# Forward pass of hybrid-attention layers with mixers, projections and feed-forward blocks

A Trainium2 kernel in raw Bass, and a series of changes to it. Each change is traced through the code, then its result is given.

The kernel keeps a 256 by 2048 activation in `X` and runs `first` for two layers, then `second` and `ffn` for two layers, each ending in a residual add into `X`. Python helpers append instructions to one queue per engine; `emit` makes a compute instruction raise its engine's `done` semaphore by one unless `inc` is false, and `hold` turns the tokens passed as `w` into semaphore waits. Weights are loaded into `RAW` and split by the Scalar and Vector engines into the float32r parts `WH` and `WL` for the projections, whose results are read through `pset`, `prow` or `ptile`. The mixers are generators that `pump` advances between projections; they take PSUM banks 4 to 7 in rotation from `bank()`, and `leave` records the token after which a bank is free. Regions of the arena `AR` are reused from stage to stage, with `barrier()` and explicit tokens ordering the reuse.

## The inputs

The reference program's inputs, by name, type and shape:

~~~text
x: float32 [1, 256, 2048]
positions: int32 [1, 256]
norm_w: float32 [2, 2048]
w_in: float32 [2, 2048, 6668]
q_norm_w: float32 [2, 64]
k_norm_w: float32 [2, 64]
sinks: float32 [2, 12]
b_conv_w: float32 [2, 31, 512]
b_conv_b: float32 [2, 512]
b_ln_w: float32 [2, 512]
b_ln_b: float32 [2, 512]
b_pw_w: float32 [2, 512, 512]
b_pw_b: float32 [2, 512]
c_conv_w: float32 [2, 4, 2304]
c_a_log: float32 [2, 6]
c_dt_bias: float32 [2, 6]
c_onorm_w: float32 [2, 128]
w_out: float32 [2, 2048, 2048]
ln1_g_2: float32 [2, 2048]
w_in_2: float32 [2, 2048, 6176]
diff_lambda_2: float32 [2, 4, 64]
rel_bias_2: float32 [32, 8]
gla_gate_w_2: float32 [2, 2, 16, 256]
gla_gate_b_2: float32 [2, 2, 256]
ret_decay_logit_2: float32 [2, 2, 4]
head_gain_2: float32 [2, 2048]
w_o_2: float32 [2, 2048, 2048]
ln2_g_2: float32 [2, 2048]
w_up_2: float32 [2, 2048, 11264]
conv_w_2: float32 [2, 3, 11264]
conv_b_2: float32 [2, 11264]
w_down_2: float32 [2, 5632, 2048]
final_g_2: float32 [2048]
~~~

## The kernel

This version passes the check below. Parts that the changes do not touch are left out, as marked.

~~~python
from contextlib import ExitStack
import math
import numpy as np
import concourse.bass as bass
from concourse import mybir
F32 = mybir.dt.float32
F32R = mybir.dt.float32r
I32 = mybir.dt.int32
ACT = mybir.ActivationFunctionType
ALU = mybir.AluOpType
AX = mybir.AxisListType
MUL, ADD, SUB, MAX, MIN, GE = ALU.mult, ALU.add, ALU.subtract, ALU.max, ALU.min, ALU.is_ge
D, T, IN1, IN2, DFF = 2048, 256, 6668, 6176, 5632
NEG = -1.0e30
LEVELS = (1, 2, 4, 8, 16, 32, 64)
NRAW, NW = 4, 3
KP = 2
def shape_constants():
    f = np.float32
    j = np.arange(128)[:, None]
    i = np.arange(128)[None, :]
    c1 = [np.eye(128), (j <= i) * 1.0, np.where(i >= j, 0.0, NEG)]
# ... lines 23 to 44 left out
    cos = np.tile(np.cos(ang.astype(np.float64)), (4, 1))
    sin = np.tile(np.sin(ang.astype(np.float64)), (4, 1))
    rot = np.zeros((128, 128))
    for c in range(128):
        if c % 64 < 32:
            rot[c + 32, c] = -1.0
        else:
            rot[c - 32, c] = 1.0
    c3 = np.concatenate([r, np.maximum(r, 0), np.maximum(-r, 0), cos, sin, rot], axis=1).astype(f)
    rel = np.arange(-255, 256)
    n = np.abs(rel)
    nf = np.maximum(n, 1).astype(f)
    large = 8 + (np.log(nf / f(8)) / f(math.log(16)) * f(8)).astype(np.int32)
    bucket = np.where(rel > 0, 16, 0) + np.where(n < 8, n, np.minimum(large, 15))
    hot = np.zeros((32, 512), f)
    hot[bucket, np.arange(511)] = 1.0
    return {"c1": c1, "c2": c2, "c3": c3, "c4": hot}
def program(nc, a, out):
    with ExitStack() as ctx:
        def sb(name, shape, dt=F32):
            return ctx.enter_context(nc.sbuf_tensor(name, shape, dt))
        def sem(name):
            return ctx.enter_context(nc.semaphore(name))
        names = ["PE", "ACT", "DVE", "POOL", "SP"]
# ... lines 69 to 74 left out
        def hold(eng, w):
# ... lines 76 to 84 left out
            for k, v in flat.items():
                if passed[eng].get(k, 0) < v:
                    passed[eng][k] = v
                    s = done[k] if isinstance(k, str) else semv[k]
                    queue[eng].append((waiter[eng].wait_ge, (s, v), {}, None))
        def emit(eng, fn, args, kw, w, inc=True):
            hold(eng, w)
            if inc:
                count[eng] += 1
                queue[eng].append((fn, args, kw, (done[eng], 1)))
                return (eng, count[eng])
            queue[eng].append((fn, args, kw, None))
            return None
        def V(fn, *args, w=None, **kw):
            return emit("DVE", fn, args, kw, [w])
        def S(fn, *args, w=None, **kw):
            return emit("ACT", fn, args, kw, [w])
        def G_(fn, *args, w=None, **kw):
            return emit("POOL", fn, args, kw, [w])
        def MM(o, l, r, start, stop, w=None, inc=True, sg=False):
            return emit("PE", nc.tensor.matmul, (o, l, r),
                        dict(start=start, stop=stop, skip_group_check=sg), [w], inc)
        def TR(o, i, w=None, inc=True):
            return emit("PE", nc.tensor.transpose, (o, i, ident), {}, [w], inc)
        sem_n = [0]
        def dma_sem(name):
            sem_n[0] += 1
            semv[sem_n[0]] = sem(name)
            count[sem_n[0]] = 0
            return sem_n[0]
        def dma(eng, dst, src, s, w=None, **kw):
            fn = {"SP": nc.sync, "POOL": nc.gpsimd, "ACT": nc.scalar}[eng].dma_start
            hold(eng, [w])
            count[s] += 16
            queue[eng].append((fn, (dst, src), kw, (semv[s], 16)))
            return (s, count[s])
        def last(*engs):
            return [(e, count[e]) for e in engs if count[e]]
        act, dv = nc.scalar.activation, nc.vector
        tt, ts, stt, cp = dv.tensor_tensor, dv.tensor_scalar, dv.scalar_tensor_tensor, dv.tensor_copy
        red, rcp, pred = dv.tensor_reduce, dv.reciprocal, dv.copy_predicated
        X = sb("X", [128, 2, D])
# ... lines 127 to 130 left out
        RAW = sb("RAW", [128, NRAW, KP * 512])
        WH = sb("WH", [128, NW, KP * 512], F32R)
        WL = sb("WL", [128, NW, KP * 512], F32R)
        GT = sb("GT", [128, 16, 256])
        AR = sb("AR", [128, 17408])
        SM = sb("SM", [128, 768])
        C1 = sb("C1", [128, 1552])
        PRM = sb("PRM", [128, 1264])
        PB = sb("PB", [128, 1024])
        ONES = sb("ONES", [128, 128])
        PS = ctx.enter_context(nc.psum_tensor("PS", [128, 8, 512], F32))
        scr = nc.dram_tensor("bias_scratch", [8, 128, 512], F32, kind="Internal")
        ident = C1[:, 0:128]
        UINC = C1[:, 128:256]
        MINC = C1[:, 256:384]
        MS = [C1[:, 384 + 128 * n:512 + 128 * n] for n in range(7)]
        MATT = C1[:, 1280:1536]
        MCAU = C1[:, 1408:1536]
        INVF = C1[:, 1536:1544]
        EPS = C1[:, 1544:1545]
        def ar(o, *shape):
            n = int(np.prod(shape))
            v = AR[:, o:o + n]
            if len(shape) == 2:
                v = v.rearrange("p (a b) -> p a b", b=shape[1])
            elif len(shape) == 3:
                v = v.rearrange("p (a b c) -> p a b c", b=shape[1], c=shape[2])
            return v
        def flat(v):
            return v.rearrange("p a b -> p (a b)")
        mb = {"at": 0, "free": {4: None, 5: None, 6: None, 7: None}}
        def bank():
            b = 4 + mb["at"] % 4
            mb["at"] += 1
            return b, mb["free"][b]
        def leave(b, tok):
            mb["free"][b] = tok
        plan = []
        jobs = {}
        def add_job(name, mat, segs, kt0, kts):
            width = sum(s[1] for s in segs)
            ids = []
            for k in range(0, kts, KP):
                ids.append(len(plan))
                plan.append((mat, segs, width, kt0 + k))
            jobs[name] = (ids, width, kts)
# ... lines 177 to 210 left out
        def raw_view(j):
            return RAW[:, j % NRAW, 0:KP * plan[j][2]]
# ... lines 213 to 224 left out
        def split_to(upto):
            while st["split"] < min(upto, len(plan)):
                j = st["split"]
                feed(j + NRAW)
                n = KP * plan[j][2]
                r, h, lo = raw_view(j), WH[:, j % NW, 0:n], WL[:, j % NW, 0:n]
                th = S(act, h, r, ACT.Copy, w=[raw_tok[j], w_free[j % NW]])
                tl = V(tt, lo, r, h.bitcast(F32), SUB, w=[th, raw_tok[j], w_free[j % NW]])
                w_tok[j] = [th, tl]
                raw_free[j % NRAW] = [th, tl]
                st["split"] += 1
                feed(j + NRAW + 1)
        gens = []
        def pump():
            for g in list(gens):
                try:
                    next(g)
                except StopIteration:
                    gens.remove(g)
        def drain(which=None):
            while gens if which is None else which in gens:
                pump()
# ... lines 247 to 280 left out
        def gdone(s, tok):
            gset["free"][s] = tok
            pump()
        def pset(s):
            return PS[:, 2 * s:2 * s + 2, :]
        def prow(s):
            return pset(s).rearrange("p b n -> p (b n)")
        def ptile(s, c):
            return PS[:, 2 * s + c // 2, 256 * (c % 2):256 * (c % 2) + 256]
# ... lines 290 to 298 left out
        POS = SM[:, 760:762]
# ... lines 300 to 302 left out
        def rowload(src, n):
            o = pbo[0]
            pbo[0] += n
            dma("ACT", PB[:, o:o + n], src.rearrange("(o n) -> o n", o=1).broadcast_to([128, n]), s_c)
            return PB[:, o:o + n]
        QW = [rowload(a["q_norm_w"][l], 64) for l in range(2)]
        KW = [rowload(a["k_norm_w"][l], 64) for l in range(2)]
        SK = [rowload(a["sinks"][l], 12) for l in range(2)]
        ALG = [rowload(a["c_a_log"][l], 6) for l in range(2)]
        DTB = [rowload(a["c_dt_bias"][l], 6) for l in range(2)]
        LAMP = [rowload(a["diff_lambda_2"][l].rearrange("a b -> (a b)"), 256) for l in range(2)]
        RDL = [rowload(a["ret_decay_logit_2"][l].rearrange("a b -> (a b)"), 8) for l in range(2)]
        ROPE = PB[:, 860:892]
# ... lines 316 to 318 left out
        def add_rows(key, src2d):
            col[key] = sum(r[1] for r in rows)
            rows.append((src2d, src2d.shape[0]))
        def chan(v):
            return v.rearrange("(c p) -> c p", p=128)
# ... lines 324 to 361 left out
        def P(key, c=0, n=1):
            return PRM[:, col[key] + c:col[key] + c + n]
# ... lines 364 to 368 left out
        PF = SM[:, 0:2]
# ... lines 370 to 372 left out
            t0 = V(ts, ang[:, 8 * t:8 * t + 8], INVF, PF[:, t:t + 1], None, MUL, w=[t0, tcon])
        kq = SM[:, 24:40]
        t0 = V(ts, kq, ang, float(np.float32(1 / (2 * math.pi))), None, MUL, w=t0)
        t0 = V(ts, kq, kq, 12582912.0, None, ADD, w=t0)
        t0 = V(ts, kq, kq, -12582912.0, None, ADD, w=t0)
        c_a = 6.28125
        c_b = float(np.uint32(int(np.float32(2 * math.pi - c_a).view(np.uint32)) & 0xFFFFF000).view(np.float32))
        c_c = float(np.float32(2 * math.pi - c_a - c_b))
        for c in (c_a, c_b, c_c):
            t0 = V(stt, ang, kq, -c, ang, MUL, ADD, w=t0)
        lim = 3.1415925
        t0 = V(ts, ang, ang, lim, -lim, MIN, MAX, w=t0)
        SINT, COST = ROPE[:, 0:16], ROPE[:, 16:32]
        ab = SM[:, 40:56]
        t1 = S(act, SINT, ang, ACT.Sin, w=t0)
        t1 = S(act, ab, ang, ACT.Abs, w=t1)
        t2 = V(ts, ab, ab, -1.0, float(np.float32(math.pi / 2)), MUL, ADD, w=t1)
        trope = S(act, COST, ab, ACT.Sin, w=t2)
        HOT = AR[0:32, 4096:4608]
        RB = AR[0:32, 4608:4616]
        s_h = dma_sem("hot")
        dma("ACT", HOT, a["c4"], s_h)
        thot = dma("ACT", RB, a["rel_bias_2"], s_h)
        s_scr = dma_sem("scratch")
        tscr = None
        for h in range(8):
            b, fr = bank()
            tm = MM(PS[:, b, :], RB[:, h:h + 1].broadcast_to([32, 128]), HOT, True, True, w=[thot, fr])
            tc_ = V(cp, AR[:, 5120 + 512 * h:5632 + 512 * h], PS[:, b, :], w=tm)
            leave(b, tc_)
            tscr = dma("ACT", scr[h], AR[:, 5120 + 512 * h:5632 + 512 * h], s_scr, w=tc_)
        ready_all = [tcon, tp, te, to, trope, tscr, tx]
        s_misc = dma_sem("misc")
        def barrier():
            w = last("PE", "ACT", "DVE")
            for e in ("PE", "ACT", "DVE"):
                hold(e, [x for x in w])
        def rsqrt_into(dst, src, scale, w, post=-0.5):
            t = S(act, dst, src, ACT.Ln, bias=EPS, scale=scale, w=[w, te])
            return S(act, dst, dst, ACT.Exp, scale=post, w=t), t
        def two(v):
            return v.rearrange("p (a b) -> p a b", b=256)
        def make_h(key, xready):
            XN = ar(0, 2, D)
            ss = SM[:, 64:66]
            ta = []
            for t in range(2):
                ta.append(S(act, XN[:, t, :], X[:, t, :], ACT.Square, accum_out=ss[:, t:t + 1], w=xready))
            tr, _ = rsqrt_into(ss, ss, 1.0 / D, ta)
            tn = []
            for t in range(2):
                tn.append(V(ts, XN[:, t, :], X[:, t, :], ss[:, t:t + 1], None, MUL, w=[tr, ta]))
            split = [None] * 8
            for kp in range(8):
                b, fr = bank()
                for k in range(2):
                    for t in range(2):
                        c = 2 * kp + k
                        tk = TR(PS[:, b, 256 * k + 128 * t:256 * k + 128 * t + 128], XN[:, t, 128 * c:128 * c + 128],
                                w=[tn[t], fr], inc=(k == 1 and t == 1))
                H = ar(4096 + 512 * (kp % 3), 2, 256)
                w2 = P(key, 2 * kp, 2).unsqueeze(2).broadcast_to([128, 2, 256])
                th = V(tt, H, two(PS[:, b, :]), w2, MUL, w=[tk, split[kp - 3] if kp >= 3 else None])
                leave(b, th)
                split[kp] = split2(H, Ah[:, 2 * kp:2 * kp + 2, :], Al[:, 2 * kp:2 * kp + 2, :], th)
            return Ah, Al, split
        def split2(src, hi, lo, w):
            t1 = S(act, hi, src, ACT.Copy, w=w)
            t2 = V(tt, lo, src, hi.bitcast(F32), SUB, w=[t1, w])
            return [t1, t2]
        thg = {"free": None}
        def gate(s, tok, dst, o, n, THG):
            src = prow(s)[:, o:o + n]
            t1 = S(act, THG[:, 0:n], src, ACT.Tanh, scale=0.5, w=[tok, thg["free"]])
            t2 = V(stt, dst, THG[:, 0:n], 1.0, src, ADD, MUL, w=t1)
            thg["free"] = t2
            return t2
        def col_sums(rhs, w):
            b, fr = bank()
            return b, MM(PS[:, b, 0:rhs.shape[1]], ONES[:, :], rhs, True, True, w=[w, fr])
        def head_norm(b, n, tok, O, SQ, tiles, gains, gated, factor, ofree):
            w = 256 * n
            t1 = S(act, O[:, 0:w], PS[:, b, 0:w], ACT.Copy, w=[tok, ofree])
            leave(b, t1)
            t2 = S(act, SQ[:, 0:w], O[:, 0:w], ACT.Square, w=[t1])
            yield
            b2, tm = col_sums(SQ[:, 0:w], t2)
            yield
            t3 = S(act, SQ[:, 0:w], PS[:, b2, 0:w], ACT.Ln, bias=EPS, scale=1.0 / 128, w=tm)
            leave(b2, t3)
            t4 = S(act, SQ[:, 0:w], SQ[:, 0:w], ACT.Exp, scale=-0.5, w=t3)
            t5 = V(tt, O[:, 0:w], O[:, 0:w], SQ[:, 0:w], MUL, w=t4)
            res = []
            for i, (tile, gain) in enumerate(zip(tiles, gains)):
                o = O[:, 256 * i:256 * i + 256]
                if gated:
                    res.append(V(stt, GT[:, tile, :], o, gain, GT[:, tile, :], MUL, MUL, w=[t5, gated]))
                else:
                    res.append(V(ts, GT[:, tile, :], o, gain, factor, MUL, MUL, w=[t5]))
            return res
        def softplus(z, e, u, c, n_w, out_):
            t = S(act, e, z, ACT.Abs, w=n_w)
            t = S(act, e, e, ACT.Exp, scale=-1.0, w=t)
            t = V(ts, u, e, 1.0, None, ADD, w=t)
            t = V(ts, c, u, -1.0, None, ADD, w=t)
            t = V(tt, c, e, c, SUB, w=t)
            tl = S(act, e, u, ACT.Ln, w=t)
            t = V(rcp, u, u, w=tl)
            t = V(tt, c, c, u, MUL, w=t)
            t = V(tt, c, c, e, ADD, w=[t, tl])
            return V(stt, out_, z, 0.0, c, MAX, ADD, w=t)
        def project(l, tag, ready):
            split = []
            for k in range(8):
                split.append(split2(GT[:, 2 * k:2 * k + 2, :], Ah[:, 2 * k:2 * k + 2, :], Al[:, 2 * k:2 * k + 2, :], ready))
            res = []
            for c in range(4):
                s, tok = gemm((tag, l, c), "a", (Ah, Al, split))
                xs = X[:, :, 512 * c:512 * c + 512]
                t = V(tt, xs, pset(s), xs, ADD, w=tok)
                gdone(s, t)
                res.append(t)
            return res
        def first(l, xready):
            h = make_h(("norm", l), xready)
            Q = ar(0, 18, 256)
            DT = ar(4608, 12, 128)
            LT = ar(6144, 12, 128)
            XT = ar(7680, 6, 128)
            LX = ar(8448, 6, 128)
            KB = ar(9216, 6, 256)
            AA = ar(9216, 12, 128)
            TM = ar(10752, 12, 128)
            TTM = ar(12288, 12, 128)
            MT = ar(13824, 2, 512)
            THG = ar(14848, 1024)
            HB = ar(15872, 4, 256)
            QK = ar(4608, 2, 1024)
            VV = ar(6656, 2, 256)
            BA = SM[:, 80:104].rearrange("p (t n) -> p t n", t=2)
            sq = {}
            def mixer_c():
                BETA = SM[:, 104:116].rearrange("p (t n) -> p t n", t=2)
                Z = SM[:, 116:128].rearrange("p (t n) -> p t n", t=2)
                G = SM[:, 128:140].rearrange("p (t n) -> p t n", t=2)
                E_, U_, C_ = SM[:, 140:152], SM[:, 152:164], SM[:, 164:176]
                NEA = SM[:, 176:182]
                GC = SM[:, 184:196].rearrange("p (t n) -> p t n", t=2)
                XG = SM[:, 196:202]
# ... lines 522 to 558 left out
                for r in range(6):
                    SQ = ar(10752 + 1024 * (r % 2), 512)
                    RS = ar(11264 + 1024 * (r % 2), 512)
# ... lines 562 to 613 left out
                RV = ar(0, 12, 128)
                UU = ar(1536, 12, 128)
# ... lines 616 to 636 left out
                for n in range(7):
                    ta = []
                    for g in range(3):
                        M = MT[:, mi % 2, :].rearrange("p (a b) -> p a b", b=128)
# ... lines 641 to 716 left out
                for g in range(3):
# ... lines 718 to 726 left out
                    O, SQ = ar(10752 + 1024 * (g % 2), 512), ar(11264 + 1024 * (g % 2), 512)
# ... lines 728 to 732 left out
            def mixer_b():
                ACC = ar(0, 4, 256)
                TB = ar(1024, 4, 256)
                PW = ar(2048, 4, 512)
# ... lines 737 to 790 left out
            def mixer_a():
                QT = ar(9216, 10, 256)
                SQT = ar(11776, 2, 1024)
                SC = ar(7168, 2, 512)
                PT = ar(8192, 2, 512)
                KS = ar(13824, 2, 256)
# ... lines 797 to 813 left out
                for t_ in range(2):
                    hv = QK[:, t_, :].rearrange("p (h d) -> p h d", d=64)
                    x1, x2 = hv[:, :, 0:8], hv[:, :, 8:16]
                    cs = COST[:, 8 * t_:8 * t_ + 8].unsqueeze(1).broadcast_to([128, 16, 8])
                    sn = SINT[:, 8 * t_:8 * t_ + 8].unsqueeze(1).broadcast_to([128, 16, 8])
                    tmp = [SM[:, 240 + 128 * i:368 + 128 * i].rearrange("p (h d) -> p h d", d=8) for i in range(4)]
                    wv = [tn, trp, trope]
# ... lines 821 to 825 left out
                for t_ in range(2):
                    src = QK[:, t_, 768:1024].rearrange("p (a b d) -> p a b d", b=2, d=64)
                    dst = KS[:, t_, :].rearrange("p (a b d) -> p a b d", b=2, d=64)
                    for e in range(2):
                        tks.append(V(cp, dst[:, :, e, :], src[:, :, 1 - e, :], w=trp))
                tqt = []
                for c2 in range(5):
                    b, fr = bank()
                    for e in range(2):
                        c = 2 * c2 + e
                        for t_ in range(2):
                            src = QK[:, t_, 128 * c:128 * c + 128] if c < 8 else KS[:, t_, 128 * (c - 8):128 * (c - 8) + 128]
                            tk = TR(PS[:, b, 256 * e + 128 * t_:256 * e + 128 * t_ + 128], src, w=[tks, trp, fr])
                    yield
                    tqt.append(S(act, flat(QT[:, 2 * c2:2 * c2 + 2, :]), PS[:, b, :], ACT.Copy, w=[tk, sq["c"]]))
                    leave(b, tqt[-1])
                res = []
                sfree, pfree = [None, None], [None, None]
                for n, (t_, h0) in enumerate([(t_, h0) for t_ in (1, 0) for h0 in range(0, 12, 2)]):
                    nk = 1 + t_
                    W = 128 * nk
                    b, fr = bank()
                    tk = None
                    for e in range(2):
                        hh = h0 + e
                        kv = hh // 3
                        base = 64 * (hh % 2)
                        kt = (6 if kv % 2 == hh % 2 else 8) + kv // 2
                        tk = MM(PS[:, b, W * e:W * e + W], QT[base:base + 64, hh // 2, 128 * t_:128 * t_ + 128],
                                QT[base:base + 64, kt, 0:W], True, True, w=[tqt, fr, tk])
                    yield
                    s3 = SC[:, n % 2, 0:2 * W].rearrange("p (a b) -> p a b", b=W)
                    mask = (MATT if t_ else MCAU).unsqueeze(1).broadcast_to([128, 2, W])
                    pv = PS[:, b, 0:2 * W].rearrange("p (a b) -> p a b", b=W)
                    t = V(stt, s3, pv, 0.125, mask, MUL, ADD, w=[tk, sfree[n % 2]])
                    leave(b, t)
                    m = SM[:, 752:754] if n % 2 else SM[:, 754:756]
                    rs = SM[:, 756:758] if n % 2 else SM[:, 758:760]
                    sk = SK[l][:, h0:h0 + 2]
                    t = V(red, m, s3, AX.X, MAX, w=t)
                    t = V(tt, m, m, sk, MAX, w=t)
# ... lines 867 to 876 left out
                    t = V(rcp, rs, rs, w=t)
                    t = V(tt, s3, s3, rs.unsqueeze(2).broadcast_to([128, 2, W]), MUL, w=t)
                    yield
                    b, fr = bank()
# ... lines 881 to 906 left out
            def chain():
                yield from mixer_c()
                sq["cdone"] = True
                yield from mixer_b()
                while "aready" not in sq:
                    yield
                yield from mixer_a()
            qkv = []
            tza = []
            for name, kind, segs in C1CH:
# ... lines 917 to 944 left out
                elif name == "uba":
                    t = S(act, flat(HB), prow(s), ACT.Copy, w=tok)
                    sq["hb"] = t
                elif name == "ubg":
# ... lines 949 to 952 left out
                elif name == "zb":
                    t = gate(s, tok, flat(GT[:, 6:10, :]), 0, 1024, THG)
                    sq["zb"] = t
                elif name == "za0":
                    t = gate(s, tok, flat(GT[:, 0:4, :]), 0, 1024, THG)
                    tza.append(t)
                elif name == "za1":
                    t = gate(s, tok, flat(GT[:, 4:6, :]), 0, 512, THG)
                    sq["za"] = [tza, t]
                elif name in ("qa0", "qa1"):
                    while "cdone" not in sq:
                        pump()
                    o = 512 * int(name[2])
                    t = S(act, QK[:, :, o:o + 512], pset(s), ACT.Copy, w=[tok, sq["c"]])
                    sq["qk"] = t
                elif name == "va":
                    t = S(act, VV, pset(s)[:, :, 0:256], ACT.Copy, w=[tok, sq["c"]])
                    sq["va"] = t
                gdone(s, t)
            sq["aready"] = True
            drain()
            barrier()
            return project(l, "1o", last("DVE", "ACT"))
        def second(l, xready):
            h = make_h(("ln1", l), xready)
            lam0 = 0.8 - 0.6 * math.exp(-0.3 * l)
            RQK = ar(0, 4, 256)
            RVV = ar(1024, 2, 512)
            THG = ar(2048, 1024)
            GQ, GK = ar(3072, 2, 256), ar(3584, 2, 256)
            GV = ar(4096, 2, 512)
            LA = ar(5120, 2, 2, 256)
            EE = ar(6144, 2, 512)
            QE = ar(7168, 2, 512)
            KE = ar(8192, 2, 512)
            AT = ar(9216, 4, 2, 256)
            W2 = ar(11264, 2304)
            MB = ar(13568, 896)
            DQ = ar(8192, 8, 256)
            DV = ar(10240, 2, 1024)
            BI = ar(12288, 8, 384)
            O_, SQ_ = ar(16384, 512), ar(16896, 512)
            GA = SM[:, 0:64].rearrange("p (t n) -> p t n", t=2)
            sq = {}
            tc2 = dma("POOL", AR[:, 11264:14464], a["c2"], s_misc, w=last("PE", "ACT", "DVE"))
            def gla():
                GAT = ar(14464, 2, 256)
                GW = ar(14976, 2, 256)
                tm0 = V(dv.memset, GAT[0:32, :, :], 1.0, w=sq["ga"])
                tw = None
                for d in range(2):
                    tw = dma("POOL", GW[0:16, d, :], a["gla_gate_w_2"][l, d], s_misc, w=sq["ga"])
                    tw = dma("POOL", GW[16:17, d, :], a["gla_gate_b_2"][l, d:d + 1, :], s_misc, w=sq["ga"])
                b, fr = bank()
                for d in range(2):
# ... lines 1008 to 1026 left out
                    t1 = softplus(z, ar(6656, 512), ar(7168, 512), ar(7680, 512), t1, laf)
                    tl.append(V(ts, laf, laf, -1.0 / 16, None, MUL, w=t1))
                    yield
                tat = []
                for t_ in range(2):
                    b, fr = bank()
                    tk = None
                    for hd in (0, 2, 1, 3):
                        base, c = 64 * (hd % 2), hd // 2
                        tk = MM(PS[:, b, 128 * hd:128 * hd + 128], GK[base:base + 64, c, 128 * t_:128 * t_ + 128],
                                GQ[base:base + 64, c, 128 * t_:128 * t_ + 128], True, True,
                                w=[sq["gqk"], fr, tk if hd == 1 else None])
                    yield
                    t1 = V(stt, AT[:, :, t_, 128 * t_:128 * t_ + 128], PS[:, b, :].rearrange("p (a b) -> p a b", b=128), 2.0,
                           ident.unsqueeze(1).broadcast_to([128, 4, 128]), MUL, MUL, w=tk)
                    leave(b, t1)
                    tat.append(t1)
                kfree = [None, None]
                for n in range(8):
                    for d in range(2):
                        b, fr = bank()
                        for c in range(2):
                            for t_ in range(2):
                                wi = 9 * d + (n if n < 7 else 7 + t_)
                                tk = MM(PS[:, b, 256 * c + 128 * t_:256 * c + 128 * t_ + 128],
                                        LA[:, d, t_, 128 * c:128 * c + 128], W2[:, 128 * wi:128 * wi + 128], True, True,
# ... lines 1053 to 1055 left out
                        leave(b, t1)
                        tq = V(tt, QE[:, d, :], flat(GQ), EE[:, d, :], MUL, w=[t1, kfree[d], tl])
                        tk_ = V(tt, KE[:, d, :], flat(GK), EE[:, d, :], MUL, w=[t1, kfree[d], tl])
                        yield
                        qe, ke = two(QE[:, d, :]), two(KE[:, d, :])
                        if n < 7:
                            mask = (MS[n] if d == 0 else MB[:, 128 * n:128 * n + 128]).bitcast(I32)
                            mask = mask.unsqueeze(1).broadcast_to([128, 4, 128])
                            pairs = [(0, 0), (1, 1)]
                        else:
                            pairs = [(0, 1)] if d == 0 else [(1, 0)]
                        tks, bs = [], []
                        for jt, it in pairs:
                            b, fr = bank()
                            tk = None
                            for hd in (0, 2, 1, 3):
                                base, c = 64 * (hd % 2), hd // 2
                                tk = MM(PS[:, b, 128 * hd:128 * hd + 128], ke[base:base + 64, c, 128 * jt:128 * jt + 128],
                                        qe[base:base + 64, c, 128 * it:128 * it + 128], True, True,
                                        w=[tq, tk_, fr, tk if hd == 1 else None])
                            tks.append(tk)
                            bs.append(b)
                        kfree[d] = [tk, tq, tk_]
                        yield
                        for (jt, it), tk, b in zip(pairs, tks, bs):
                            dst = AT[:, :, jt, 128 * it:128 * it + 128]
                            pv = PS[:, b, :].rearrange("p (a b) -> p a b", b=128)
                            if n < 7:
                                t1 = V(pred, dst, mask, pv, w=[tk, tat])
                            else:
                                t1 = V(cp, dst, pv, w=[tk])
                            tat.append(t1)
                            leave(b, t1)
                res, of = [], None
                for g in range(2):
                    b, fr = bank()
                    for e in range(2):
                        hd = 2 * g + e
                        for jt in range(2):
                            tk = MM(PS[:, b, 256 * e:256 * e + 256], GV[:, jt, 128 * hd:128 * hd + 128], AT[:, hd, jt, :],
                                    jt == 0, jt == 1, w=[tat, sq["gv"], fr])
                    yield
# ... lines 1098 to 1101 left out
            def ret():
                DD = ar(3072, 4, 384)
                E1, E2 = ar(4608, 384), ar(4992, 384)
                R0, RP, RN = ar(5376, 384), ar(5760, 384), ar(6144, 384)
                CO, SI = ar(6528, 256), ar(6784, 256)
                RO = ar(7040, 128)
                CT = ar(7168, 2, 512)
                TP = ar(7168, 2, 512)
                LG = SM[:, 64:72]
# ... lines 1111 to 1139 left out
                for g in range(2):
                    tcs = []
                    for e in range(2):
                        hd = 2 * g + e
                        base, c = 64 * (hd % 2), hd // 2
                        b, fr = bank()
                        for jt in range(2):
                            tk = MM(PS[:, b, 256 * jt:256 * jt + 256], RQK[base:base + 64, 2 + c, 128 * jt:128 * jt + 128],
                                    RQK[base:base + 64, c, :], True, True, w=[tr, fr])
                        yield
                        for jt in range(2):
                            t1 = V(stt, CT[:, e, 256 * jt:256 * jt + 256], PS[:, b, 256 * jt:256 * jt + 256], 0.125,
                                   DD[:, hd, 128 - 128 * jt:384 - 128 * jt], MUL, MUL, w=[tk, td, tr, cfree[e]])
                        leave(b, t1)
                        tcs.append(t1)
                    yield
                    b, fr = bank()
                    for e in range(2):
                        hd = 2 * g + e
                        for jt in range(2):
                            tk = MM(PS[:, b, 256 * e:256 * e + 256], RVV[:, jt, 128 * hd:128 * hd + 128],
                                    CT[:, e, 256 * jt:256 * jt + 256], jt == 0, jt == 1, w=[tcs, sq["rv"], fr])
                    cfree = [tk, tk]
                    yield
                    tiles = [12 + 2 * g, 13 + 2 * g]
                    of = yield from head_norm(b, 2, tk, O_, SQ_, tiles, [P(("hg", l), i) for i in tiles], [sq["rg"]], 0.0, of)
                    res += of
                sq["ret"] = res
            def diff(h0):
                SC = ar(15360, 2, 512)
                PT = ar(0, 2, 512)
                of = sq.get("of", [sq["ret"]])
                sf = [None, None]
                pf = sq.get("pf")
                tl = sq["lam"]
                NL = SM[:, 104:105]
                for g in range(2):
                    tpt = []
                    for e in range(2):
                        hd = h0 + 2 * g + e
                        bt = None
                        for qt in range(2):
                            b, fr = bank()
                            tk = None
                            for m_ in range(2):
                                base = 64 * m_
                                tk = MM(PS[:, b, 256 * m_:256 * m_ + 256],
                                        DQ[base:base + 64, hd, 128 * qt:128 * qt + 128], GT[base:base + 64, hd, :], True, True,
                                        w=[sq["dq"], sq["dk"], fr, tk])
                            yield
                            s3 = two(SC[:, qt, :])
                            bias = BI[:, hd, 128 - 128 * qt:384 - 128 * qt].unsqueeze(1).broadcast_to([128, 2, 256])
                            t = V(stt, s3, two(PS[:, b, :]), 0.125, bias, MUL, ADD, w=[tk, sf[qt], sq["bias"]])
                            leave(b, t)
                            m = SM[:, 112 + 8 * qt:114 + 8 * qt]
# ... lines 1195 to 1206 left out
                            yield
                            if bt is None:
                                bt, frt = bank()
                            for k in range(2):
                                tk = TR(PS[:, bt, 256 * k + 128 * qt:256 * k + 128 * qt + 128], s3[:, 0, 128 * k:128 * k + 128],
                                        w=[t, frt])
                            sf[qt] = tk
                        yield
                        tpt.append(S(act, PT[:, e, :], PS[:, bt, :], ACT.Copy, w=[tk, pf]))
                        leave(bt, tpt[-1])
                    yield
                    bo, fro = bank()
                    for e in range(2):
                        hd = h0 + 2 * g + e
                        for k in range(2):
                            tk = MM(PS[:, bo, 256 * e:256 * e + 256], DV[:, k, 128 * hd:128 * hd + 128],
                                    PT[:, e, 256 * k:256 * k + 256], k == 0, k == 1, w=[tpt, sq["dv"], fro])
                    pf = tk
                    sq["pf"] = pf
                    yield
                    tiles = [h0 + 2 * g, h0 + 2 * g + 1]
                    of = yield from head_norm(bo, 2, tk, O_, SQ_, tiles, [P(("hg", l), i) for i in tiles], None,
                                              float(np.float32(1.0 - lam0)), of)
                    sq["of"] = of
            LP = LAMP[l].rearrange("p (a b) -> p a b", b=64)
            t1 = V(tt, LP[:, 0, :], LP[:, 0, :], LP[:, 1, :], MUL)
            t2 = V(tt, LP[:, 2, :], LP[:, 2, :], LP[:, 3, :], MUL)
            LM = SM[:, 106:108]
# ... lines 1235 to 1239 left out
            def chain():
# ... lines 1241 to 1243 left out
                for hh in range(8):
                    src = bass.AP(tensor=scr, offset=hh * 128 * 512 + 127, ap=[[511, 128], [1, 384]])
                    sq["bias"] = dma("POOL", BI[:, hh, :], src, s_misc, w=[sq["gla"], tscr])
                while "rready" not in sq:
                    yield
# ... lines 1249 to 1255 left out
            def need_gla():
                while "gdone" not in sq:
                    pump()
            for name, kind, segs in C2CH:
# ... lines 1260 to 1263 left out
                elif name == "ga":
                    t = S(act, GA, pset(s)[:, :, 0:32], ACT.Copy, w=tok)
                elif name == "gv":
                    t = S(act, GV, pset(s), ACT.Copy, w=tok)
                elif name == "gr":
                    t = gate(s, tok, flat(GT[:, 8:12, :]), 0, 1024, THG)
                elif name == "rqk":
                    t = S(act, flat(RQK), prow(s), ACT.Copy, w=tok)
                elif name == "rv":
                    t = S(act, RVV, pset(s), ACT.Copy, w=tok)
                elif name == "rg":
                    t = gate(s, tok, flat(GT[:, 12:16, :]), 0, 1024, THG)
                elif name[:2] == "dq":
                    need_gla()
                    o = 4 * int(name[2])
                    t = S(act, flat(DQ[:, o:o + 4, :]), prow(s), ACT.Copy, w=[tok, sq["gla"]])
                elif name[:2] == "dk":
                    o = 4 * int(name[2])
                    t = S(act, flat(GT[:, o:o + 4, :]), prow(s), ACT.Copy, w=tok)
                elif name[:2] == "dv":
                    o = 512 * int(name[2])
                    t = S(act, DV[:, :, o:o + 512], pset(s), ACT.Copy, w=[tok, sq["gla"]])
                sq[name if name[0] != "d" else name[:2]] = t
                if name == "gv":
                    gens.append(chain())
                if name == "rg":
                    sq["rready"] = True
                if name in ("dv0", "dv1"):
                    sq["d" + name[2]] = True
                gdone(s, t)
            drain()
            barrier()
            return project(l, "2o", last("DVE", "ACT"))
        def ffn(l, xready):
            h = make_h(("ln2", l), xready)
            CO = [ar(6144, 4, 256), ar(7168, 4, 256)]
            TH = [ar(8192, 2, 256), ar(8704, 2, 256)]
            cfree = [None, None]
            zsplit = {}
            zfree = [None, None]
            res = [None] * 4
            for g in range(12):
                if g < 11:
                    toks = []
                    for c in (2 * g, 2 * g + 1):
                        s, tok = gemm(("up", l, c), "b", h)
                        u = c % 2
                        cols = [2 * c, 2 * c + 1, 44 + 2 * c, 44 + 2 * c + 1]
                        ta = []
                        for i, q in enumerate(cols):
                            ta.append(S(act, CO[u][:, i, :], ptile(s, i), ACT.Identity, bias=P(("fcb", l), q),
                                        scale=P(("fcw", l), 88 + q), w=[tok, cfree[u]]))
                        t2 = [ta] * 4
                        for i, q in enumerate(cols):
                            t2[i] = V(stt, CO[u][:, i, 1:256], ptile(s, i)[:, 0:255], P(("fcw", l), q),
                                      CO[u][:, i, 1:256], MUL, ADD, w=ta)
                        for i, q in enumerate(cols):
                            t2[i] = V(stt, CO[u][:, i, 0:255], ptile(s, i)[:, 1:256], P(("fcw", l), 176 + q),
                                      CO[u][:, i, 0:255], MUL, ADD, w=t2[i])
                        av, gv = flat(CO[u][:, 0:2, :]), flat(CO[u][:, 2:4, :])
                        th = flat(TH[u])
                        t3 = S(act, th, gv, ACT.Tanh, scale=0.5, w=t2)
                        t4 = V(stt, th, th, 1.0, gv, ADD, MUL, w=t3)
                        t5 = V(stt, av, th, 0.5, av, MUL, MUL, w=t4)
                        z0 = 4 * (g % 2) + 2 * u
                        sp = split2(CO[u][:, 0:2, :], Zh[:, z0:z0 + 2, :], Zl[:, z0:z0 + 2, :], [t5, zfree[g % 2]])
                        cfree[u] = sp
                        toks.append(sp)
                        gdone(s, t2)
                    zsplit[g] = toks
                if g > 0:
                    p = g - 1
                    for c in range(4):
                        s, tok = gemm(("dn", l, p, c), "a", (Zh, Zl, zsplit[p]), kt0=4 * (p % 2))
                        xs = X[:, :, 512 * c:512 * c + 512]
                        t = V(tt, xs, pset(s), xs, ADD, w=[tok, res[c]])
                        gdone(s, t)
                        res[c] = t
                    zfree[p % 2] = tok
            return res
        xr = [tx, ready_all]
        hold("PE", ready_all)
        hold("ACT", ready_all)
        hold("DVE", ready_all)
        for l in range(2):
            xr = first(l, xr)
            barrier()
        for l in range(2):
            xr = second(l, xr)
            barrier()
            xr = ffn(l, xr)
            barrier()
        FG = ar(4096, D)
        XN = ar(0, 2, D)
        tf = dma("ACT", FG, a["final_g_2"].rearrange("(o n) -> o n", o=1).broadcast_to([128, D]), s_h, w=xr)
        ss = SM[:, 64:66]
        ta = []
        for t in range(2):
            ta.append(S(act, XN[:, t, :], X[:, t, :], ACT.Square, accum_out=ss[:, t:t + 1], w=xr))
        tr, _ = rsqrt_into(ss, ss, 1.0 / D, ta)
        s_o = dma_sem("outs")
        for t in range(2):
            tk = V(stt, XN[:, t, :], X[:, t, :], ss[:, t:t + 1], FG, MUL, MUL, w=[tr, tf])
            to = dma("SP", out[0, 128 * t:128 * t + 128, :], XN[:, t, :], s_o, w=tk)
        hold("SP", [to, tscr])
        block = ctx.enter_context(nc.Block())
        def run(eng, name):
            for fn, args, kw, inc in queue[name]:
                r = fn(*args, **kw)
                if inc:
                    r.then_inc(*inc)
        @block.tensor
        def _(eng):
            run(eng, "PE")
        @block.scalar
        def _(eng):
            run(eng, "ACT")
        @block.vector
        def _(eng):
            run(eng, "DVE")
        @block.gpsimd
        def _(eng):
            run(eng, "POOL")
        @block.sync
        def _(eng):
            run(eng, "SP")
_INS = ["x", "positions", "norm_w", "w_in", "q_norm_w", "k_norm_w", "sinks", "b_conv_w", "b_conv_b", "b_ln_w",
# ... lines 1391 to 1393 left out
def kernel(**inputs):
# ... lines 1395 to 1398 left out
    for name, arr in list(((n, inputs[n]) for n in _INS)) + list(shape_constants().items()):
        arr = np.ascontiguousarray(arr)
        arrays[f"in_{name}"] = arr
        aps[name] = nc.dram_tensor(f"in_{name}", arr.shape, mybir.dt.from_np(arr.dtype), kind="ExternalInput").ap()
    out = nc.dram_tensor("out_0", (1, T, D), F32, kind="ExternalOutput").ap()
# ... lines 1404 to 1407 left out
~~~

## The check

Each version is built for the chip and then run in the instruction-level simulator with its race detector on. The run must end, and the outputs must be finite and agree with the reference within bounds. A version can fail by a data race (a PSUM bank conflict among them), a semaphore race, a deadlock, NaN or inf, wrong values, a read of memory that it has not written, or a refusal by the build. The simulator fills memory that was never written with NaN and refuses most reads of bytes that still belong to an earlier tile.

## Change 1, to the kernel above

~~~diff
--- before.py
+++ after.py
@@ -59,7 +59,7 @@
     hot = np.zeros((32, 512), f)
     hot[bucket, np.arange(511)] = 1.0
     return {"c1": c1, "c2": c2, "c3": c3, "c4": hot}
-def program(nc, a, out):
+def program(nc, a, out, stop=None, dump=None):
     with ExitStack() as ctx:
         def sb(name, shape, dt=F32):
             return ctx.enter_context(nc.sbuf_tensor(name, shape, dt))
@@ -376,6 +376,7 @@
         t0 = V(ts, kq, kq, 12582912.0, None, ADD, w=t0)
         t0 = V(ts, kq, kq, -12582912.0, None, ADD, w=t0)
         c_a = 6.28125
+        c_b = float(np.float32(2 * math.pi - c_a).view(np.uint32) & np.uint32(0xFFFFF000))
         c_b = float(np.uint32(int(np.float32(2 * math.pi - c_a).view(np.uint32)) & 0xFFFFF000).view(np.float32))
         c_c = float(np.float32(2 * math.pi - c_a - c_b))
         for c in (c_a, c_b, c_c):
@@ -972,6 +973,8 @@
             sq["aready"] = True
             drain()
             barrier()
+            if dump:
+                dump(l, GT, V, last)
             return project(l, "1o", last("DVE", "ACT"))
         def second(l, xready):
             h = make_h(("ln1", l), xready)
@@ -1167,14 +1170,14 @@
                 sq["ret"] = res
             def diff(h0):
                 SC = ar(15360, 2, 512)
-                PT = ar(0, 2, 512)
+                PT = ar(0, 512)
                 of = sq.get("of", [sq["ret"]])
                 sf = [None, None]
                 pf = sq.get("pf")
                 tl = sq["lam"]
                 NL = SM[:, 104:105]
                 for g in range(2):
-                    tpt = []
+                    bo, fro = bank()
                     for e in range(2):
                         hd = h0 + 2 * g + e
                         bt = None
@@ -1212,17 +1215,14 @@
                                         w=[t, frt])
                             sf[qt] = tk
                         yield
-                        tpt.append(S(act, PT[:, e, :], PS[:, bt, :], ACT.Copy, w=[tk, pf]))
-                        leave(bt, tpt[-1])
-                    yield
-                    bo, fro = bank()
-                    for e in range(2):
-                        hd = h0 + 2 * g + e
+                        t = S(act, PT, PS[:, bt, :], ACT.Copy, w=[tk, pf])
+                        leave(bt, t)
+                        yield
                         for k in range(2):
                             tk = MM(PS[:, bo, 256 * e:256 * e + 256], DV[:, k, 128 * hd:128 * hd + 128],
-                                    PT[:, e, 256 * k:256 * k + 256], k == 0, k == 1, w=[tpt, sq["dv"], fro])
-                    pf = tk
-                    sq["pf"] = pf
+                                    PT[:, 256 * k:256 * k + 256], k == 0, k == 1, w=[t, sq["dv"], fro])
+                        pf = tk
+                        sq["pf"] = pf
                     yield
                     tiles = [h0 + 2 * g, h0 + 2 * g + 1]
                     of = yield from head_norm(bo, 2, tk, O_, SQ_, tiles, [P(("hg", l), i) for i in tiles], None,
@@ -1293,14 +1293,17 @@
                 gdone(s, t)
             drain()
             barrier()
+            if dump:
+                dump(2 + 2 * l, GT, V, last)
             return project(l, "2o", last("DVE", "ACT"))
         def ffn(l, xready):
             h = make_h(("ln2", l), xready)
-            CO = [ar(6144, 4, 256), ar(7168, 4, 256)]
+            CO = ar(6144, 2, 4, 256) if False else [ar(6144, 4, 256), ar(7168, 4, 256)]
             TH = [ar(8192, 2, 256), ar(8704, 2, 256)]
             cfree = [None, None]
             zsplit = {}
             zfree = [None, None]
+            ts_ = 2048
             res = [None] * 4
             for g in range(12):
                 if g < 11:
~~~

The change gives `diff` one 512-wide `PT` reused per head, takes bank `bo` before the score loop, runs each head's value matmuls inside it, and adds unused hooks and assignments. Two things are to be checked: whether `bank()` hands out no bank equal to `bo` until `head_norm` has read it, and whether `pf` orders each write of `PT` after the matmuls that read its previous contents.

`bank()` returns `4 + mb["at"] % 4`, so a bank number comes back on the fourth call after it was given, and the token beside it is whatever `leave` stored last. In `diff`, `bo, fro = bank()` opens a group. Head `e = 0` then makes three calls: scores for `qt = 0`, `bt`, scores for `qt = 1`. The next call, scores for `e = 1` and `qt = 0`, returns the number of `bo`. No `leave` has been made for it, so `fr` is the old `fro` and holds nothing back. The two score matmuls of `e = 1` fill all 512 columns, over the value product of `e = 0` in columns 0–255. The value matmuls of `e = 1` later rewrite only columns 256–511.

`PT` is written with `w=[tk, pf]`, and after each head `pf = tk` names the `k = 1` value matmul. Matmuls complete in program order, so that token covers both reads; `sq["pf"]` carries it to the next call. `PT` is safe.

`head_norm` copies 512 columns of `bo`, so the first head of every pair is normalised from raw scores.

Verdict: it gives wrong values.

Result: the version gave wrong values.

~~~text
output 0 (1, 256, 2048): relative error 8.167e-01 (under 2e-2 is asked for); farthest at (0, 130, 1555): 9.75986385345459 for -23.729761123657227
~~~

## Change 2, to the kernel above

This one passes the check and is taken as given; some later changes start from it.

~~~diff
--- before.py
+++ after.py
@@ -59,7 +59,7 @@
     hot = np.zeros((32, 512), f)
     hot[bucket, np.arange(511)] = 1.0
     return {"c1": c1, "c2": c2, "c3": c3, "c4": hot}
-def program(nc, a, out):
+def program(nc, a, out, stop=None, dump=None):
     with ExitStack() as ctx:
         def sb(name, shape, dt=F32):
             return ctx.enter_context(nc.sbuf_tensor(name, shape, dt))
@@ -376,6 +376,7 @@
         t0 = V(ts, kq, kq, 12582912.0, None, ADD, w=t0)
         t0 = V(ts, kq, kq, -12582912.0, None, ADD, w=t0)
         c_a = 6.28125
+        c_b = float(np.float32(2 * math.pi - c_a).view(np.uint32) & np.uint32(0xFFFFF000))
         c_b = float(np.uint32(int(np.float32(2 * math.pi - c_a).view(np.uint32)) & 0xFFFFF000).view(np.float32))
         c_c = float(np.float32(2 * math.pi - c_a - c_b))
         for c in (c_a, c_b, c_c):
@@ -1296,7 +1297,7 @@
             return project(l, "2o", last("DVE", "ACT"))
         def ffn(l, xready):
             h = make_h(("ln2", l), xready)
-            CO = [ar(6144, 4, 256), ar(7168, 4, 256)]
+            CO = ar(6144, 2, 4, 256) if False else [ar(6144, 4, 256), ar(7168, 4, 256)]
             TH = [ar(8192, 2, 256), ar(8704, 2, 256)]
             cfree = [None, None]
             zsplit = {}
~~~

## Change 3, on top of change 2

~~~diff
--- before.py
+++ after.py
@@ -973,6 +973,8 @@
             sq["aready"] = True
             drain()
             barrier()
+            if dump:
+                dump(l, GT, V, last)
             return project(l, "1o", last("DVE", "ACT"))
         def second(l, xready):
             h = make_h(("ln1", l), xready)
@@ -1181,12 +1183,11 @@
                         bt = None
                         for qt in range(2):
                             b, fr = bank()
-                            tk = None
                             for m_ in range(2):
                                 base = 64 * m_
                                 tk = MM(PS[:, b, 256 * m_:256 * m_ + 256],
                                         DQ[base:base + 64, hd, 128 * qt:128 * qt + 128], GT[base:base + 64, hd, :], True, True,
-                                        w=[sq["dq"], sq["dk"], fr, tk])
+                                        w=[sq["dq"], sq["dk"], fr])
                             yield
                             s3 = two(SC[:, qt, :])
                             bias = BI[:, hd, 128 - 128 * qt:384 - 128 * qt].unsqueeze(1).broadcast_to([128, 2, 256])
@@ -1294,6 +1295,8 @@
                 gdone(s, t)
             drain()
             barrier()
+            if dump:
+                dump(2 + 2 * l, GT, V, last)
             return project(l, "2o", last("DVE", "ACT"))
         def ffn(l, xready):
             h = make_h(("ln2", l), xready)
@@ -1302,6 +1305,7 @@
             cfree = [None, None]
             zsplit = {}
             zfree = [None, None]
+            ts_ = 2048
             res = [None] * 4
             for g in range(12):
                 if g < 11:
~~~

The change removes the wait on the preceding `tk` from the paired score matmuls in `diff`, and adds optional `dump` calls and an unused `ts_`. Two things are to be checked: whether the matmuls on partitions 0–63 and 64–127 may write `PS[:, b, :]` with no wait between them, and whether the last `tk` alone tells the following `stt` that both halves of the bank are complete.

In the `m_` loop `base = 64 * m_`, so the stationary operand `DQ[base:base + 64, hd, ...]` lies on partitions 0–63 and then on 64–127: two row tiles of the array. Both outputs cover 128 partitions of one bank `b`, in columns 0–255 and 256–511. The version it starts from listed `tk`, which made the second matmul wait for the first. The list is now `[sq["dq"], sq["dk"], fr]`, and `hold` queues a wait only where `passed[eng].get(k, 0) < v`. The first matmul has already passed those three, so the second carries no wait.

The Trainium skill's page "PSUM — Partial Sum Buffer" states that writes from different row tiles of one tiling mode into one bank and quadrant collide, disjoint columns being no protection, and that software must order them. At 256 columns each, these two overlap in time.

Each matmul raises `done["PE"]` by one, and matmuls complete in program order, so the last `tk` does tell `stt` that both have ended. That orders the reader only. The two writers race at the first head's `qt = 0`.

Verdict: it fails with a data race.

Result: the version failed with a data race.

~~~text
PsumBankConflict: PSUM bank conflict (core 0): PE WRITE(PS) and the earlier PE WRITE(PS) both use PSUM bank 4, partitions 0-31, and nothing orders them: the earlier instruction is PE instruction #8641 and engine PE is only synchronized with PE instructions through #8640. PSUM collision: two Tensor Engine matmuls from different row tiles (stationary operands at SBUF partitions 0 and 64, tiling mode 64x128) write the same PSUM bank quadrant (partitions 0-127 and 0-127) without ordering. The PE array runs different row tiles of one tiling mode concurrently; on trn2 this is NRT error 1004 (PSUM_COLLISION) at 4 or more fp32 columns per matmul and silently wrong sums at 1-2 columns. Order the two with a semaphore wait, or put them on different banks. (neuron-cc's scheduler fences such pairs, in a pass concourse does not run; Tile serializes the accesses to each PSUM bank.)
[cut]
~~~

## Change 4, on top of change 2

~~~diff
--- before.py
+++ after.py
@@ -846,14 +846,13 @@
                     nk = 1 + t_
                     W = 128 * nk
                     b, fr = bank()
-                    tk = None
                     for e in range(2):
                         hh = h0 + e
                         kv = hh // 3
                         base = 64 * (hh % 2)
                         kt = (6 if kv % 2 == hh % 2 else 8) + kv // 2
                         tk = MM(PS[:, b, W * e:W * e + W], QT[base:base + 64, hh // 2, 128 * t_:128 * t_ + 128],
-                                QT[base:base + 64, kt, 0:W], True, True, w=[tqt, fr, tk])
+                                QT[base:base + 64, kt, 0:W], True, True, w=[tqt, fr])
                     yield
                     s3 = SC[:, n % 2, 0:2 * W].rearrange("p (a b) -> p a b", b=W)
                     mask = (MATT if t_ else MCAU).unsqueeze(1).broadcast_to([128, 2, W])
@@ -973,6 +972,8 @@
             sq["aready"] = True
             drain()
             barrier()
+            if dump:
+                dump(l, GT, V, last)
             return project(l, "1o", last("DVE", "ACT"))
         def second(l, xready):
             h = make_h(("ln1", l), xready)
@@ -1031,12 +1032,10 @@
                 tat = []
                 for t_ in range(2):
                     b, fr = bank()
-                    tk = None
-                    for hd in (0, 2, 1, 3):
+                    for hd in range(4):
                         base, c = 64 * (hd % 2), hd // 2
                         tk = MM(PS[:, b, 128 * hd:128 * hd + 128], GK[base:base + 64, c, 128 * t_:128 * t_ + 128],
-                                GQ[base:base + 64, c, 128 * t_:128 * t_ + 128], True, True,
-                                w=[sq["gqk"], fr, tk if hd == 1 else None])
+                                GQ[base:base + 64, c, 128 * t_:128 * t_ + 128], True, True, w=[sq["gqk"], fr])
                     yield
                     t1 = V(stt, AT[:, :, t_, 128 * t_:128 * t_ + 128], PS[:, b, :].rearrange("p (a b) -> p a b", b=128), 2.0,
                            ident.unsqueeze(1).broadcast_to([128, 4, 128]), MUL, MUL, w=tk)
@@ -1068,12 +1067,10 @@
                         tks, bs = [], []
                         for jt, it in pairs:
                             b, fr = bank()
-                            tk = None
-                            for hd in (0, 2, 1, 3):
+                            for hd in range(4):
                                 base, c = 64 * (hd % 2), hd // 2
                                 tk = MM(PS[:, b, 128 * hd:128 * hd + 128], ke[base:base + 64, c, 128 * jt:128 * jt + 128],
-                                        qe[base:base + 64, c, 128 * it:128 * it + 128], True, True,
-                                        w=[tq, tk_, fr, tk if hd == 1 else None])
+                                        qe[base:base + 64, c, 128 * it:128 * it + 128], True, True, w=[tq, tk_, fr])
                             tks.append(tk)
                             bs.append(b)
                         kfree[d] = [tk, tq, tk_]
@@ -1168,25 +1165,24 @@
                 sq["ret"] = res
             def diff(h0):
                 SC = ar(15360, 2, 512)
-                PT = ar(0, 2, 512)
+                PT = ar(0, 512)
                 of = sq.get("of", [sq["ret"]])
                 sf = [None, None]
                 pf = sq.get("pf")
                 tl = sq["lam"]
                 NL = SM[:, 104:105]
                 for g in range(2):
-                    tpt = []
+                    bo, fro = bank()
                     for e in range(2):
                         hd = h0 + 2 * g + e
                         bt = None
                         for qt in range(2):
                             b, fr = bank()
-                            tk = None
                             for m_ in range(2):
                                 base = 64 * m_
                                 tk = MM(PS[:, b, 256 * m_:256 * m_ + 256],
                                         DQ[base:base + 64, hd, 128 * qt:128 * qt + 128], GT[base:base + 64, hd, :], True, True,
-                                        w=[sq["dq"], sq["dk"], fr, tk])
+                                        w=[sq["dq"], sq["dk"], fr])
                             yield
                             s3 = two(SC[:, qt, :])
                             bias = BI[:, hd, 128 - 128 * qt:384 - 128 * qt].unsqueeze(1).broadcast_to([128, 2, 256])
@@ -1213,17 +1209,14 @@
                                         w=[t, frt])
                             sf[qt] = tk
                         yield
-                        tpt.append(S(act, PT[:, e, :], PS[:, bt, :], ACT.Copy, w=[tk, pf]))
-                        leave(bt, tpt[-1])
-                    yield
-                    bo, fro = bank()
-                    for e in range(2):
-                        hd = h0 + 2 * g + e
+                        t = S(act, PT, PS[:, bt, :], ACT.Copy, w=[tk, pf])
+                        leave(bt, t)
+                        yield
                         for k in range(2):
                             tk = MM(PS[:, bo, 256 * e:256 * e + 256], DV[:, k, 128 * hd:128 * hd + 128],
-                                    PT[:, e, 256 * k:256 * k + 256], k == 0, k == 1, w=[tpt, sq["dv"], fro])
-                    pf = tk
-                    sq["pf"] = pf
+                                    PT[:, 256 * k:256 * k + 256], k == 0, k == 1, w=[t, sq["dv"], fro])
+                        pf = tk
+                        sq["pf"] = pf
                     yield
                     tiles = [h0 + 2 * g, h0 + 2 * g + 1]
                     of = yield from head_norm(bo, 2, tk, O_, SQ_, tiles, [P(("hg", l), i) for i in tiles], None,
@@ -1294,6 +1287,8 @@
                 gdone(s, t)
             drain()
             barrier()
+            if dump:
+                dump(2 + 2 * l, GT, V, last)
             return project(l, "2o", last("DVE", "ACT"))
         def ffn(l, xready):
             h = make_h(("ln2", l), xready)
@@ -1302,6 +1297,7 @@
             cfree = [None, None]
             zsplit = {}
             zfree = [None, None]
+            ts_ = 2048
             res = [None] * 4
             for g in range(12):
                 if g < 11:
@@ -1356,7 +1352,7 @@
             barrier()
         FG = ar(4096, D)
         XN = ar(0, 2, D)
-        tf = dma("ACT", FG, a["final_g_2"].rearrange("(o n) -> o n", o=1).broadcast_to([128, D]), s_h, w=xr)
+        tf = dma("ACT", FG, a["final_g_2"].rearrange("(o n) -> o n", o=1).broadcast_to([128, D]), s_misc, w=xr)
         ss = SM[:, 64:66]
         ta = []
         for t in range(2):
~~~

The change drops waits between score matmuls in `mixer_a`, `gla` and `diff`, reuses one 512-wide `PT` for every head with `bo` taken early, and moves the `FG` load to `s_misc`. Two things are to be checked: whether matmuls from different 64-partition halves may write one `PS` bank without a wait between them, and whether bank `bo` stays out of `bank()`'s rotation until `head_norm` reads it.

The first pass of `mixer_a`'s score loop has `t_ = 1` and `h0 = 0`, so `W` is 256. For `e = 0`, `hh = 0` gives `base = 0` and `kt = 6`; for `e = 1`, `hh = 1` gives `base = 64` and `kt = 8`. The outputs are columns 0–255 and 256–511 of one `PS[:, b, :]`, on all 128 partitions. With `w=[tqt, fr]` for both, the second finds every token already in `passed` and gets no wait. By the Trainium skill's page "PSUM — Partial Sum Buffer", two row tiles writing one bank and quadrant collide unless software orders them. This pair is unordered. `gla`, now alternating bases 0, 64, 0, 64, and `diff` repeat the fault.

In `diff`, `bo` is followed by three `bank()` calls for `e = 0`. The rotation has four banks, so the first score bank of `e = 1` is `bo` again, with no `leave` between, and its scores overwrite the value product. That second fault corrupts values, but `first` runs before `second`, so the race in `mixer_a` is met first.

Verdict: it fails with a data race.

Result: the version failed with a data race.

~~~text
PsumBankConflict: PSUM bank conflict (core 0): PE WRITE(PS) and the earlier PE WRITE(PS) both use PSUM bank 5, partitions 0-31, and nothing orders them: the earlier instruction is PE instruction #2855 and engine PE is only synchronized with PE instructions through #2854. PSUM collision: two Tensor Engine matmuls from different row tiles (stationary operands at SBUF partitions 0 and 64, tiling mode 64x128) write the same PSUM bank quadrant (partitions 0-127 and 0-127) without ordering. The PE array runs different row tiles of one tiling mode concurrently; on trn2 this is NRT error 1004 (PSUM_COLLISION) at 4 or more fp32 columns per matmul and silently wrong sums at 1-2 columns. Order the two with a semaphore wait, or put them on different banks. (neuron-cc's scheduler fences such pairs, in a pass concourse does not run; Tile serializes the accesses to each PSUM bank.)
[cut]
~~~

## Change 5, to the kernel above

~~~diff
--- before.py
+++ after.py
@@ -1030,12 +1030,10 @@
                 tat = []
                 for t_ in range(2):
                     b, fr = bank()
-                    tk = None
-                    for hd in (0, 2, 1, 3):
+                    for hd in range(4):
                         base, c = 64 * (hd % 2), hd // 2
                         tk = MM(PS[:, b, 128 * hd:128 * hd + 128], GK[base:base + 64, c, 128 * t_:128 * t_ + 128],
-                                GQ[base:base + 64, c, 128 * t_:128 * t_ + 128], True, True,
-                                w=[sq["gqk"], fr, tk if hd == 1 else None])
+                                GQ[base:base + 64, c, 128 * t_:128 * t_ + 128], True, True, w=[sq["gqk"], fr])
                     yield
                     t1 = V(stt, AT[:, :, t_, 128 * t_:128 * t_ + 128], PS[:, b, :].rearrange("p (a b) -> p a b", b=128), 2.0,
                            ident.unsqueeze(1).broadcast_to([128, 4, 128]), MUL, MUL, w=tk)
@@ -1067,12 +1065,10 @@
                         tks, bs = [], []
                         for jt, it in pairs:
                             b, fr = bank()
-                            tk = None
-                            for hd in (0, 2, 1, 3):
+                            for hd in range(4):
                                 base, c = 64 * (hd % 2), hd // 2
                                 tk = MM(PS[:, b, 128 * hd:128 * hd + 128], ke[base:base + 64, c, 128 * jt:128 * jt + 128],
-                                        qe[base:base + 64, c, 128 * it:128 * it + 128], True, True,
-                                        w=[tq, tk_, fr, tk if hd == 1 else None])
+                                        qe[base:base + 64, c, 128 * it:128 * it + 128], True, True, w=[tq, tk_, fr])
                             tks.append(tk)
                             bs.append(b)
                         kfree[d] = [tk, tq, tk_]
~~~

The change issues `gla`'s two groups of score matmuls in plain head order 0 to 3 and removes the wait placed before head 1. Two things are to be checked: whether successive matmuls with `base` 0 and `base` 64 may write the same `PS[:, b, :]` bank unordered by a semaphore, and whether the final `tk` covers all four heads for the vector instruction that reads the bank.

In `gla`, `base, c = 64 * (hd % 2), hd // 2`, so `range(4)` gives bases 0, 64, 0, 64. Head `hd` writes columns `128 * hd` to `128 * hd + 127` of one `PS[:, b, :]`, on 128 partitions, with `GK[base:base + 64, ...]` stationary. Heads 0 and 1 are therefore neighbouring matmuls on different row tiles with the same bank as target. Their list is `[sq["gqk"], fr]`; head 0 passes both tokens, and `hold` adds nothing for head 1. The Trainium skill's page "PSUM — Partial Sum Buffer" forbids different row tiles from accessing one bank and quadrant together and leaves the ordering to software. Nothing here supplies it.

All four matmuls raise `done["PE"]`, and matmuls complete in program order, so the `tk` of head 3 covers heads 0 to 3 for the `stt` that reads the bank. The reader is ordered; the writers are not.

The `tat` loop comes before the level loop, whose `ke` and `qe` matmuls carry the same fault. The race is therefore met at `t_ = 0`, between heads 0 and 1.

Verdict: it fails with a data race.

Result: the version failed with a data race.

~~~text
PsumBankConflict: PSUM bank conflict (core 0): PE WRITE(PS) and the earlier PE WRITE(PS) both use PSUM bank 6, partitions 0-31, and nothing orders them: the earlier instruction is PE instruction #7219 and engine PE is only synchronized with PE instructions through #7144. PSUM collision: two Tensor Engine matmuls from different row tiles (stationary operands at SBUF partitions 0 and 64, tiling mode 64x128) write the same PSUM bank quadrant (partitions 0-127 and 0-127) without ordering. The PE array runs different row tiles of one tiling mode concurrently; on trn2 this is NRT error 1004 (PSUM_COLLISION) at 4 or more fp32 columns per matmul and silently wrong sums at 1-2 columns. Order the two with a semaphore wait, or put them on different banks. (neuron-cc's scheduler fences such pairs, in a pass concourse does not run; Tile serializes the accesses to each PSUM bank.)
[cut]
~~~
